# Hybrid layer: gated state-space scan, dilated attention, output projection, gated embedding

A Trainium2 kernel in Tile, and a series of changes to it. Each change is traced through the code, then its result is given.

The kernel splits fp32 operands into high and low parts, so that `mm3` forms each product from three matmuls into a PSUM bank, and weights stream through `load_w` into, by default, eight slots per tag. The state-space loop runs nine iterations: `kern_build` and `table` prepare factors on VectorE and GpSimd, `kern_pe`, `scan_pe` and `ssm_out` run on TensorE, and ScalarE copies banks out and applies Gelu. `fill` draws gate steps from one generator between these parts, and `ssm_store` transposes finished `ygt` tiles and stores them to DRAM. Attention then works block by block with a row extreme, Exp, transposing DMAs and a gate read back from `sa_s`, followed by the projections. Tile accesses are ordered by the framework's semaphores and slot releases, while `T.held` and the `AH.last` chain hold matmuls, transposes and the activations issued through `AH` to code order in the state-space loop.

## The inputs

The reference program's inputs, by name, type and shape:

~~~text
x: float32 [1, 1024, 1024]
p: float32 [1, 1, 1024, 256]
mix_norm: float32 [1, 1024]
w_in: float32 [1, 1024, 3072]
q_norm: float32 [1, 64]
k_norm: float32 [1, 64]
lambda_re: float32 [1, 32, 64]
lambda_im: float32 [1, 32, 64]
log_dt: float32 [1, 32]
b_re: float32 [1, 32, 64, 16]
b_im: float32 [1, 32, 64, 16]
c_re: float32 [1, 32, 16, 64]
c_im: float32 [1, 32, 16, 64]
d_skip: float32 [1, 512]
w_glu: float32 [1, 512, 512]
b_glu: float32 [1, 512]
w_out: float32 [1, 1024, 1024]
ple_norm: float32 [1, 1024]
w_ple_gate: float32 [1, 1024, 1024]
w_ple_proj: float32 [1, 256, 1024]
~~~

## The kernel

This version passes the check below. Parts that the changes do not touch are left out, as marked.

~~~python
import math
from contextlib import ExitStack
import numpy as np
import concourse.bass as bass
import concourse.tile as tile
from concourse import mybir
from concourse._compat import with_exitstack
F32 = mybir.dt.float32
F32R = mybir.dt.float32r
F16 = mybir.dt.float16
I32 = mybir.dt.int32
AF = mybir.ActivationFunctionType
OP = mybir.AluOpType
AX = mybir.AxisListType
BANKS = {"big": 2, "s": 3, "t": 2, "pv": 1}
PSUM = bass.MemoryType.PSUM
DRAM = bass.MemoryType.DRAM
AHEAD = 3000
WARM = 5
XA = 1
MX = "S"
GL = "QV"
GLA = "Q"
UE = "QV"
SB2 = "QQQQQQQV"
GA = 1
GB = ("big", "s", "big", "s")
LASTC = ((0, 512), (512, 768), (768, 1024))
FP = 1000
FRP = 1000
RY = "V"
F7 = "s"
HOLD = (0, 1, 4, 5)
BO = (0, 1, 2, 3, 4, 5, 6, 7)
NA = (0, 1)
YP = (1000, 1000)
SE = "VVVVVQV"
XC = 512
RAW = (3, 2)
LE = ["Q"] * 3 + ["QV"] * 5
HE = ["V"] * 3 + ["AV"] * 5
EY = "QVQVQVQV"
LG = "QV"
LO = {"s": "QV", "a": "QV"}
LP = {"s": 3000, "a": 3000}
EM = "VVVV"
EG = "QQQQ"
EA = "QQ"
ATT = 300
GS = (1, 1, 1, 1, 1, 0, 0, 0)
VS = (1, 1, 1, 1, 1, 1, 1, 1)
VB = ("big", "big", "t", "big", "big", "big", "big", "big")
QB = ("big", "s", "big", "s")
VG = ((0, 1), (2,), (3,), (4,), (5,), (6,), (7,))
OS = (2,) * 8 + (3,) * 8
PB = {"prb": (2, 2), "hl": (2, 2), "pt": (3, 2)}
SB = (2, 1, 1, 1, 4, 4, 4, 6)
P = 128
S = 1024
D = 1024
KT = 8
NB = 8
H = 8
G = 32
EPS = 1e-6
MAGIC = 12582912.0
PI3 = (3.140625, 9.67502593994140625e-4, 1.509957990978376432e-7)
LN2 = (0.693359375, -2.12194440e-4)
EXPC = (1.9875691500e-4, 1.3981999507e-3, 8.3334519073e-3, 4.1665795894e-2, 1.6666665459e-1, 5.0000001201e-1)
SINC = (-2.3818232621796236e-08, 2.752090403416347e-06, -0.00019840767713571623, 0.008333330181173016,
        -0.16666666597353905)
COSC = (1.9899310115715143e-09, -2.7524251492344324e-07, 2.480103449754998e-05, -0.001388888420340662,
        0.04166666648348895, -0.49999999997601074)
MULT = (1, 128, 8, 2, 256, 16, 4, 512, 32, 8, 64)
@with_exitstack
def hybrid_layer(ctx: ExitStack, tc: tile.TileContext, a: dict, dbg=None):
    nc = tc.nc
    V, Q = nc.vector, nc.gpsimd
    class T:
        held = False
        @staticmethod
        def matmul(*args, **kw):
            i = nc.tensor.matmul(*args, **kw)
            if T.held:
                tc.keep_in_program_order(i)
        @staticmethod
        def transpose(*args, **kw):
            i = nc.tensor.transpose(*args, **kw)
            if T.held:
                tc.keep_in_program_order(i)
    E = {"Q": Q, "V": V}
    class AH:
        @staticmethod
        def activation(*args, **kw):
            i = nc.scalar.activation(*args, **kw)
            if AH.held:
                if AH.last is not None:
                    tc.add_manual_dep(i.ins, AH.last.name, mybir.DependencyInfo(
                        mybir.DependencyClass.NoSync, mybir.DependencyReason.DATA), reason="order")
                AH.last = i.ins
            return i
        held, last = False, None
        dma_start = staticmethod(nc.scalar.dma_start)
    A = AH
    cp = ctx.enter_context(tc.tile_pool(name="cp", bufs=1))
    ps = ctx.enter_context(tc.tile_pool(name="ps", bufs=2, space=PSUM))
    dr = ctx.enter_context(tc.tile_pool(name="dr", bufs=1, space=DRAM))
    def bank(tag, name, shape=(P, 512)):
        return ps.tile(list(shape), F32, tag=tag, name=name, bufs=BANKS[tag])
    def const(name, shape, src):
        t = cp.tile(list(shape), F32, name=name)
        nc.sync.dma_start(t, src)
        return t
    def bcast_rows(ap, n):
        return ap.unsqueeze(0).to_broadcast([P, n])
    u_s = dr.tile([4, 8, P, P], F32, name="u_s")
    k_s = dr.tile([512, 240], F32, name="k_s")
    sg_s = dr.tile([512, S], F32, name="sg_s")
    sa_s = dr.tile([NB, P, 512], F32, name="sa_s")
    yg_s = dr.tile([512, S], F32, name="yg_s")
    h_s = dr.tile([D, S], F32, name="h_s")
    def mm3(o, lh, ll, rh, rl, first, last):
        T.matmul(o, lh, rh, start=first, stop=False)
        T.matmul(o, lh, rl, start=False, stop=False)
        T.matmul(o, ll, rh, start=False, stop=last)
    def rsqrt(pool, v, shape, tag, steps=3):
        y = pool.tile(list(shape), I32, tag=tag + "y", name=tag + "y")
        t = pool.tile(list(shape), F32, tag=tag + "t", name=tag + "t")
        V.tensor_scalar(y, v.bitcast(I32), 1, None, op0=OP.logical_shift_right)
        V.tensor_scalar(y, y, -1.0, float(0x5F3759DF), op0=OP.mult, op1=OP.add)
        f = y.bitcast(F32)
        for _ in range(steps):
            V.tensor_tensor(t, f, f, op=OP.mult)
            V.scalar_tensor_tensor(t, t, -0.5, v, op0=OP.mult, op1=OP.mult)
            V.scalar_tensor_tensor(f, t, 1.5, f, op0=OP.add, op1=OP.mult)
        return f
    ident = cp.tile([P, P], F32, name="ident")
    wp = ctx.enter_context(tc.tile_pool(name="wp", bufs=4, side="right"))
    rp = ctx.enter_context(tc.tile_pool(name="rp", bufs=2, side="right"))
    ph1 = ExitStack()
    rawp = [ph1.enter_context(tc.tile_pool(name="raw1", bufs=RAW[0], side="right"))]
    xp = ph1.enter_context(tc.tile_pool(name="xp", bufs=1, side="right"))
    mixn = xp.tile([P, KT], F32, name="mixn")
    MQ = {"Q": Q, "A": A, "S": nc.sync}
    ones = cp.tile([P, 1], F32, name="ones")
    warm = cp.tile([P, 1], F32, name="warm")
    with tc.high_priority(offset=2 * AHEAD):
# ... lines 148 to 151 left out
        for _ in range(WARM):
            T.matmul(wt_, ones.to_broadcast([P, P]), ones.to_broadcast([P, 256]), start=True, stop=True)
    sp = ExitStack()
    s1 = sp.enter_context(tc.tile_pool(name="s1", bufs=1))
    wbp = sp.enter_context(tc.tile_pool(name="wbp", bufs=2))
    def load_w(pool, src, k, c0, tagp="w", gain=None, nbuf=8, lo="QV", pri=AHEAD):
        with tc.high_priority(offset=pri):
            return load_w_(pool, src, k, c0, tagp, gain, nbuf, lo)
    def load_w_(pool, src, k, c0, tagp, gain, nbuf, lo_on):
        raw = rawp[0].tile([P, 512], F32, tag="wr", name=f"{tagp}r{k}_{c0}")
        nc.sync.dma_start(raw, src[k * P:(k + 1) * P, c0:c0 + 512])
        th, tl = ("pg", "pg") if tagp == "pg" else (tagp + "h", tagp + "l")
        hi = pool.tile([P, 512], F32R, tag=th, name=f"{tagp}h{k}_{c0}", bufs=nbuf)
        lo = pool.tile([P, 512], F32R, tag=tl, name=f"{tagp}l{k}_{c0}", bufs=nbuf)
        if gain is None:
            nc.scalar.activation(hi, raw, AF.Copy)
            E[lo_on[k % len(lo_on)]].tensor_tensor(lo, raw, hi.bitcast(F32), op=OP.subtract)
        else:
            A.activation(hi, raw, AF.Copy, scale=gain)
            V.scalar_tensor_tensor(lo, raw, gain, hi.bitcast(F32), op0=OP.mult, op1=OP.subtract)
        return hi, lo
    xps = [ph1.enter_context(tc.tile_pool(name=f"x{k}", bufs=1, side="right")) for k in range(KT)]
    xh = [xps[k].tile([P, S], F32R, name=f"xh{k}") for k in range(KT)]
    xl = [xps[k].tile([P, S], F32R, name=f"xl{k}") for k in range(KT)]
    rrp = ExitStack()
    rr = rrp.enter_context(tc.tile_pool(name="rr", bufs=1, side="right"))
    rrow = rr.tile([P, S], F32, name="rrow")
    xrp = ExitStack()
    xq = xrp.enter_context(tc.tile_pool(name="xq", bufs=1, side="right"))
    ss = xq.tile([P, S], F32, name="ss")
    col = cp.tile([P, 3 * NB], F32, name="col")
    rcol, rsq_, vcol = col[:, 0:NB], col[:, NB:2 * NB], col[:, 2 * NB:3 * NB]
    def stats_cols(ss, name, out_col):
        t = bank("t", name + "c", (P, NB))
        for b in range(NB):
            T.matmul(t[:, b:b + 1], ss[:, b * P:(b + 1) * P], ones, start=True, stop=True)
        V.tensor_scalar(vcol, t, 1.0 / D, EPS, op0=OP.mult, op1=OP.add)
        r = rsqrt(cp, vcol, [P, NB], "rs")
        V.tensor_copy(out_col, r)
    def stats_rows(name, out_col, out_row):
        for n in range(2):
            m = bank("t", f"{name}r{n}")
            for b in range(4):
                T.matmul(m[:, b * P:(b + 1) * P], out_col[:, 4 * n + b:4 * n + b + 1].to_broadcast([P, P]),
                         ident, start=True, stop=True)
            V.tensor_copy(out_row[:, n * 512:(n + 1) * 512], m)
    wu = []
    acc = [bank(("big", "big", "s", "s", "s", "pv")[j], f"u{j}") for j in range(6)]
    for k in range(KT):
        xr = xq.tile([P, S], F32, tag="xr", name=f"xr{k}", bufs=4)
# ... lines 202 to 225 left out
    uraw = [xq.tile([P, S], F32, tag="xr", name=f"uraw{f}", bufs=4) for f in range(4)]
# ... lines 227 to 240 left out
    def feat_tile(w, f, n, tag, name):
        o = bank(tag, name)
        c = slice(n * 512, (n + 1) * 512)
        for k in range(KT):
            mm3(o, w[k][0][:, f * P:(f + 1) * P], w[k][1][:, f * P:(f + 1) * P],
                xh[k][:, c], xl[k][:, c], k == 0, k == KT - 1)
        return o
    def ev(name, shape=(P, 512)):
        return rp.tile(list(shape), F32, tag="ev", name=name, bufs=4)
    def wa(name, shape, dt=F32):
        return rp.tile(list(shape), dt, tag="wa", name=name, bufs=2)
    def wb(name, shape, dt=F32):
        return wbp.tile(list(shape), dt, tag="wb", name=name, bufs=2)
    def tok_tiles(w, bs, names, tag):
        os_ = [bank(tag, name) for name in names]
        for k in range(KT):
            for o, b in zip(os_, bs):
                c = slice(b * P, (b + 1) * P)
                mm3(o, xh[k][:, c], xl[k][:, c], w[k][0], w[k][1], k == 0, k == KT - 1)
        return os_
# ... lines 261 to 282 left out
    def gate_out():
        gt_, f, n = gated.pop(0)
        A.activation(gt_, gt_, AF.Silu)
        A.dma_start(sg_s[f * P:(f + 1) * P, n * 512:(n + 1) * 512], gt_)
    gates_ = gates()
    def fill(n=1):
        for _ in range(n):
            next(gates_, None)
# ... lines 291 to 293 left out
    def p16(name):
        return s1.tile([P, G, 16], F32, tag="p16", name=name, bufs=9)
    def par(name, shape, src):
        t = p16(name) if len(shape) == 3 else s1.tile(list(shape), F32, name=name)
        for hf in range(2):
            nc.sync.dma_start(t[hf * 64:(hf + 1) * 64], src)
        return t
    lre = par("lre", [P, G], a["lambda_re"])
    lim = par("lim", [P, G], a["lambda_im"])
    ldt = s1.tile([P, G], F32, name="ldt")
# ... lines 304 to 308 left out
    dsk = s1.tile([P, 4], F32, name="dsk")
    nc.sync.dma_start(dsk, a["d_skip"])
    eye16 = s1.tile([P, 16], F32, name="eye16")
    nc.sync.dma_start(eye16, a["eye16"])
    sgn = s1.tile([P, 1], F32, name="sgn")
    V.memset(sgn[0:64], 1.0)
    V.memset(sgn[64:128], -1.0)
    mvec = s1.tile([P, 11], F32, name="mvec")
    for i_, m in enumerate(MULT):
        Q.memset(mvec[:, i_:i_ + 1], float(m))
    pa, pb = (s1.tile([P, 34, G], F32, name=n) for n in ("pa", "pb"))
# ... lines 320 to 327 left out
    def tmp(shape=(P, G), dt=F32, tag=None, bufs=12):
        cnt[0] += 1
        return s1.tile(list(shape), dt, tag=tag or "tmp", name=f"tmp{cnt[0]}", bufs=bufs)
    def named(n, shape=(P, G)):
        return s1.tile(list(shape), F32, name=n)
    def tt(o, x, y, op):
        V.tensor_tensor(o, x, y, op=op)
        return o
    def ts(o, x, s, op, s2_=None, op2=None):
        if op2 is None:
            V.tensor_scalar(o, x, s, None, op0=op)
        else:
            V.tensor_scalar(o, x, s, s2_, op0=op, op1=op2)
        return o
    def stt(o, x, s, y, op, op2):
        V.scalar_tensor_tensor(o, x, s, y, op0=op, op1=op2)
        return o
# ... lines 345 to 366 left out
    def half_turns(k, x):
        ts(k, x, 1.0 / math.pi, OP.mult, MAGIC, OP.add)
        return ts(k, k, MAGIC, OP.subtract)
    def reduced(o, k, x):
        for c in PI3:
            x = stt(o, k, -c, x, OP.mult, OP.add)
        return o
    kf = half_turns(tmp(), th)
    r = reduced(tmp(), kf, th)
    def wide(n):
        return p16(n).rearrange("p g c -> p (g c)")[:, 0:11 * G].rearrange("p (m g) -> p m g", m=11)
# ... lines 378 to 417 left out
    def bc(x, n):
        return x.unsqueeze(2).to_broadcast([P, G, n])
# ... lines 420 to 427 left out
    def turned(xa, xb, ya, yb, i, n, shape):
        mre, mim = (x[:, i:i + n].unsqueeze(2).to_broadcast(shape) for x in (mcs, msn))
        w = [p16(f"pw{i}{j}").rearrange("p g c -> p (g c)")[:, 0:n * shape[2] * G].rearrange(
            "p (s m g) -> p s m g", s=n, g=G) for j in range(2)]
        tt(ya, xa, mre, OP.mult)
        tt(w[0], xb, mim, OP.mult)
        tt(ya, ya, w[0], OP.add)
        tt(yb, xb, mre, OP.mult)
        tt(w[1], xa, mim, OP.mult)
        tt(yb, yb, w[1], OP.subtract)
    def sets(x):
        return x[:, 0:27].rearrange("p (s i) g -> p s i g", s=3)
    va, vb = sets(pa), sets(pb)
    for j, m in enumerate((1, 2, 4)):
        turned(va[:, :, 0:m], vb[:, :, 0:m], va[:, :, m:2 * m], vb[:, :, m:2 * m], 3 * j, 3, [P, 3, m, G])
    turned(*(x[:, a_:a_ + 8].unsqueeze(1) for a_ in (18, 26) for x in (pa, pb)), 10, 1, [P, 1, 8, G])
    ts(pa[0:64, 8], mcs[0:64, 9], 1.0, OP.mult)
    ts(pa[64:128, 8], msn[64:128, 9], -1.0, OP.mult)
    ts(pb[0:64, 8], msn[0:64, 9], -1.0, OP.mult)
    ts(pb[64:128, 8], mcs[64:128, 9], -1.0, OP.mult)
    def rows(x, i, n, gs):
        return x[:, i:i + n, gs].rearrange("p i g -> p g i")
    fill(3)
    for f in range(4):
        ust = [s1.tile([P, 4, P], F32, tag="ust", name=f"ust{f}{e}", bufs=3) for e in range(2)]
        for n in range(2):
            o = uraw[f][:, n * 512:(n + 1) * 512]
            v5 = "p (b c e h) -> p e c b h"
            ov, rv = (t_.rearrange(v5, b=4, c=4, e=2) for t_ in (o, rrow[:, n * 512:(n + 1) * 512]))
            for e in range(2):
              with tc.high_priority(offset=AHEAD):
                E[UE[e]].tensor_tensor(ust[e][:, :, n * 64:(n + 1) * 64].rearrange("p c (b h) -> p c b h", b=4),
                                ov[:, e], rv[:, e], op=OP.mult)
        for e in range(2):
            nc.sync.dma_start(u_s[f, 4 * e:4 * e + 4].rearrange("j p k -> p j k"), ust[e])
    xrp.close()
    s2 = sp.enter_context(tc.tile_pool(name="s2", bufs=2))
    kz = s1.tile([P, 240], F32, name="kz")
    bmt = [s1.tile([P, 320], F32, name=f"bm{j}") for j in range(2)]
    bm = [t_[:, 0:256].rearrange("p (j x) -> p j x", x=64) for t_ in bmt]
    bmd = [t_.rearrange("p (j x) -> p j x", x=80)[:, :, 0:16] for t_ in bmt]
    Q.memset(kz, 0.0)
    for j in range(2):
        Q.memset(bmt[j], 0.0)
    def q4(name, shape=(P, 4, P), tag="tt", bufs=SB[7]):
        return s2.tile(list(shape), F32, tag=tag, name=name, bufs=bufs)
    def over_l(x, n):
        return x.unsqueeze(3).to_broadcast([P, 4, n, 16])
    def over_c(x, n):
        return x.unsqueeze(2).to_broadcast([P, 4, n, 16])
    def kern_build(i):
        f, h2 = divmod(i, 2)
        gs = slice(4 * i, 4 * i + 4)
        nm = f"_{f}{h2}"
        g = q4("g" + nm, (P, 4, 8, 16), "g", SB[2])
        w = q4("gw" + nm, (P, 4, 9, 16), "cw", SB[3])
        Q.tensor_tensor(g, over_l(rows(pa, 0, 8, gs), 8), over_c(ba[:, gs], 8), op=OP.mult)
        E[SE[0]].tensor_tensor(w[:, :, 0:8], over_l(rows(pb, 0, 8, gs), 8), over_c(bb[:, gs], 8), op=OP.mult)
        E[SE[1]].tensor_tensor(g, g, w[:, :, 0:8], op=OP.add)
        cpw = q4("cp" + nm, (P, 4, 9, 16), "cp", SB[4])
        w = q4("cw" + nm, (P, 4, 9, 16), "cw", SB[3])
        Q.tensor_tensor(cpw, over_l(rows(pa, 0, 9, gs), 9), over_c(cre[:, gs], 9), op=OP.mult)
        E[SE[2]].tensor_tensor(w, over_l(rows(pb, 0, 9, gs), 9), over_c(cim[:, gs], 9), op=OP.mult)
        E[SE[3]].tensor_tensor(cpw, cpw, w, op=OP.add)
        V.tensor_copy(bmd[h2], g[:, :, 0, :])
        return g, cpw
    def kern_pe(i, g, cpw):
        f, h2 = divmod(i, 2)
        nm = f"_{f}{h2}"
        fr = slice(f * P, (f + 1) * P)
        gp = bank("t", "gp" + nm)
        for j in range(4):
            T.transpose(gp[:, j * P:(j + 1) * P], g[:, j].rearrange("p l c -> p (l c)"), ident)
        gt = [q4(f"gt{ri}" + nm, (P, 4, P), "gt", SB[5]) for ri in range(2)]
        for ri in range(2):
            A.activation(gt[ri].rearrange("p g (u s) -> p g u s", u=2),
                         gp.rearrange("p (g s) -> p g s", g=4)[:, :, 64 * ri:64 * ri + 64].unsqueeze(2)
                         .to_broadcast([P, 4, 2, 64]), AF.Copy)
        if not h2:
            kps[f] = bank("pv", f"kp{f}")
        kp = kps[f]
        for j in range(4):
            T.matmul(kp[64 * h2:64 * h2 + 64, 0:P], bm[h2][:, j, :],
                     cpw[:, j, 0:8, :].rearrange("p l c -> p (l c)"), start=j == 0, stop=j == 3)
        if h2:
            stt(kz[:, 112:128], eye16, dsk[:, f:f + 1], kp[:, 0:16], OP.mult, OP.add)
            A.activation(kz[:, 128:240], kp[:, 16:P], AF.Copy)
            nc.sync.dma_start(k_s[fr], kz)
            wts[f] = s2.tile([P, 8, P], F32, tag="wt", name=f"wt{f}", bufs=SB[1])
            for jr in range(8):
                nc.sync.dma_start(wts[f][16 * jr:16 * jr + 16],
                                  k_s[fr, 16 * jr:16 * jr + P].rearrange("(g c) f -> c g f", c=16))
        return gt
    def ssm_inputs(f):
        ut = s2.tile([P, 8, P], F32, tag="ut", name=f"ut{f}", bufs=SB[0])
        nc.sync.dma_start(ut.rearrange("p g k -> p (g k)"), u_s[f].rearrange("j (c g) k -> (j c) (g k)", g=8))
        return ut
    def table(i):
        gs = slice(4 * i, 4 * i + 4)
        nm = f"_{i // 2}{i % 2}"
        tc_, tf = q4("tc" + nm, tag="e", bufs=SB[6]), q4("tf" + nm, tag="e", bufs=SB[6])
        def hi_(x):
            return rows(x, 9, 8, gs).unsqueeze(3).to_broadcast([P, 4, 8, 16])
        def lo_(x):
            return rows(x, 18, 16, gs).unsqueeze(2).to_broadcast([P, 4, 8, 16])
        def v4(x):
            return x.rearrange("p g (a b) -> p g a b", b=16)
        w = q4("ew" + nm)
        Q.tensor_tensor(v4(tc_), hi_(pa), lo_(pa), op=OP.mult)
        E[SE[4]].tensor_tensor(v4(w), hi_(pb), lo_(pb), op=OP.mult)
        E[SE[5]].tensor_tensor(tc_, tc_, w, op=OP.subtract)
        return tc_, tf
    def table_f(tc_, tf):
        A.activation(tf[0:64], tc_[64:128], AF.Copy, scale=-1.0)
        A.activation(tf[64:128], tc_[0:64], AF.Copy)
    def scan_pe(i, gt, ut):
        nm = f"_{i // 2}{i % 2}"
        uth = ut[:, 4 * (i % 2):4 * (i % 2) + 4]
        vp = [bank("s", f"vp{ri}" + nm) for ri in range(2)]
        for ri in range(2):
            for j in range(4):
                T.matmul(vp[ri][:, j * P:(j + 1) * P], gt[ri][:, j, :], uth[:, j, :], start=True, stop=True)
        return [x.rearrange("p (g k) -> p g k", g=4) for x in vp]
    def ssm_scan(i, vp3, tc_, tf, cpw):
        g0, nm = 4 * i, f"_{i // 2}{i % 2}"
        w, w2 = q4("w" + nm), q4("wf" + nm)
        tt(w, vp3[0], tc_, OP.mult)
        tt(w2, vp3[1], tf, OP.mult)
        E[SE[6]].tensor_tensor(w, w, w2, op=OP.add)
        y = q4("y" + nm)
        for j in range(4):
            V.tensor_tensor_scan(y[:, j, :], r8[:, g0 + j:g0 + j + 1].to_broadcast([P, P]), w[:, j, :], 0.0,
                                 op0=OP.mult, op1=OP.add)
        n = P - 1
        xs = []
        for t_, eng in ((tc_, V), (tf, V)):
            x = q4(f"xpv{len(xs)}" + nm)
            Q.memset(x[:, :, 0], 0.0)
            eng.tensor_tensor(x[:, :, 1:], y[:, :, 0:n], t_[:, :, 0:n], op=OP.mult)
            xs.append(x)
        return xs
    def ssm_cp(i, cpw):
        cpi = q4(f"cpi_{i // 2}{i % 2}", (P, 4, 8, 16), "cpi", 2)
        for hf in range(2):
            A.activation(cpi[64 * hf:64 * hf + 64], cpw[64:128, :, 1:9], AF.Copy)
        A.activation(cpw[64:128, :, 1:9], cpw[0:64, :, 1:9], AF.Copy)
        return cpi
    def ssm_out(f, h2, xpv, ygt, cpw, ut, wt):
        nm = f"_{f}{h2}"
        uth, wth = ut[:, 4 * h2:4 * h2 + 4], wt[:, 4 * h2:4 * h2 + 4]
        yp = bank("s", "yp" + nm)
        for j in range(4):
            o = yp[:, j * P:(j + 1) * P]
            T.matmul(o, uth[:, j, :], wth[:, j, :], start=True, stop=False)
            T.matmul(o, xpv[0][:, j, :], cpw[:, j, 1:9, :].rearrange("p l c -> p (l c)"), start=False, stop=False)
            T.matmul(o, xpv[1][:, j, :], xpv[2][:, j].rearrange("p l c -> p (l c)"), start=False, stop=True)
        for e in range(2):
            A.activation(ygt[e][:, :, 4 * h2:4 * h2 + 4, :].rearrange("p i g c -> p g i c"),
                         yp.rearrange("p (g i c) -> p g i c", g=4, i=8)[:, :, 4 * e:4 * e + 4], AF.Gelu)
    def ssm_store(f, ygt):
        fr = slice(f * P, (f + 1) * P)
        for e in range(2):
            yt = bank("t", f"yt{f}{e}")
            for c in range(4):
                T.transpose(yt[:, c * P:(c + 1) * P],
                            ygt[1 - e][:, 3 - c].rearrange("p g c -> p (g c)"), ident)
            yo = wb(f"yo{f}{e}", (P, 8, 4, 16))
            A.activation(yo.rearrange("p b c h -> p c b h"),
                         yt.rearrange("p (c b h) -> p c b h", c=4, b=8), AF.Copy)
            nc.sync.dma_start(
                yg_s[fr].rearrange("p (b c e h) -> p b c e h", b=8, c=4, e=2)[:, :, :, e, :], yo)
    kps, wts, ygt, xpv = {}, {}, {}, {}
    gcp = {i: kern_build(i) for i in range(2)}
    tabs = {0: table(0)}
    table_f(*tabs[0])
    inp = {0: ssm_inputs(0)}
    fill(2)
    gt = {0: kern_pe(0, *gcp[0])}
    AH.held = True
    fill()
    gt[1] = kern_pe(1, *gcp[1])
    for i in range(9):
        if i:
            xpv[i - 1].append(ssm_cp(i - 1, gcp[i - 1][1]))
        if i < 8:
            f = i // 2
            if i % 2 == 0 and f < 3:
                inp[f + 1] = ssm_inputs(f + 1)
            vp3 = scan_pe(i, gt[i], inp[f])
            if i % 2 == 1 and i > 1:
                ssm_store(f - 1, ygt[f - 1])
        fill()
        if i < 8:
            xpv[i] = ssm_scan(i, vp3, *tabs[i], gcp[i][1])
        if i + 2 < 8:
            gcp[i + 2] = kern_build(i + 2)
        if i + 1 < 8:
            tabs[i + 1] = table(i + 1)
        if i:
            f, h2 = divmod(i - 1, 2)
            if not h2:
                ygt[f] = [wa(f"ygt{f}{e}", (P, 4, 8, 16)) for e in range(2)]
            ssm_out(f, h2, xpv[i - 1], ygt[f], gcp[i - 1][1], inp[f], wts[f])
        if i < 1:
            fill()
        if i + 2 < 8:
            gt[i + 2] = kern_pe(i + 2, *gcp[i + 2])
        if i + 1 < 8:
            table_f(*tabs[i + 1])
    AH.held = False
    fill(16)
    T.held = False
    ssm_store(3, ygt[3])
    sp.close()
    rrp.close()
    kvp = ExitStack()
    at = kvp.enter_context(tc.tile_pool(name="at", bufs=1))
    ph2 = ExitStack()
    b2 = ph2.enter_context(tc.tile_pool(name="b2", bufs=2))
    b3, turn = [], {}
    def b2t(tag, name, shape, bufs, dt=F32):
        return b2.tile(list(shape), dt, tag=tag, name=name, bufs=bufs)
    def buf(tag, name, shape, dt=F32):
        turn[tag] = turn.get(tag, 0) + 1
        i = b3 and turn[tag] % sum(PB[tag]) >= PB[tag][0]
        return b3[0].tile(list(shape), dt, tag=tag, name=name, bufs=PB[tag][1]) if i else \
            b2t(tag, name, shape, PB[tag][0], dt)
    def halves(name):
        return buf("hl", name, (P, 10, P), F16)
    qh, ql, ks = (at.tile([P, H, S], F16, name=n) for n in ("qh", "ql", "ks"))
    gv = b2t("prb", "gv", (P, 64), PB["prb"][0])
    vc = at.tile([P, 4, H, 2, 64], F16, name="vc")
    gq, gk = ev("gq", (P, 64)), ev("gk", (P, 64))
    nc.sync.dma_start(gq, bcast_rows(a["q_norm"], 64))
    nc.sync.dma_start(gk, bcast_rows(a["k_norm"], 64))
    gc = cp.tile([P, 4], F32, name="gc")
# ... lines 664 to 673 left out
    def per_head(x):
        return x.unsqueeze(2).to_broadcast([P, 8, 64])
    for which, c0 in (("q", 0), ("k", 512)):
        w = [load_w(wp, a["w_in"], k, c0) for k in range(KT)]
        for bp in range(4):
            ms = rp.tile([P, 2, 8], F32, tag="ms", name=f"ms{which}{bp}")
# ... lines 680 to 697 left out
            for b in (2 * bp, 2 * bp + 1):
# ... lines 699 to 708 left out
                else:
                    hl = halves(f"{which}{b}")[:, 0:8]
                    A.activation(hl[:, :, 0:64], raw, AF.Copy)
                    tt(hl[:, :, 64:128], raw, hl[:, :, 0:64], OP.subtract)
                    nc.sync.dma_start(ks[:, :, c], hl, transpose=True)
    ma, ms_ = {}, {}
    def split(hi, lo, src, eng=Q):
        A.activation(hi, src, AF.Copy)
        eng.tensor_tensor(lo, src, hi.bitcast(F32), op=OP.subtract)
    def mdense(b, n):
        return mask[:, (3 - b) * P:(3 - b + n) * P]
    def mfar(b):
        return mask[:, 4 * P + (7 - b) * 32:4 * P + (7 - b) * 32 + P]
    dense_kb = {0: (0, 1), 1: (0, 2), 2: (0, 3), 3: (0, 4), 4: (3, 5), 5: (4, 6), 6: (4, 7), 7: (4, 8)}
    def far_scores(far, b, hd):
        for qq, st_ in ((qh, True), (ql, False)):
            for c in range(4):
                T.matmul(far[32 * c:32 * c + 32], qq[:, hd, b * P + 32 * c:b * P + 32 * c + 32],
                         ks[:, hd, 0:512].rearrange("p (b q) -> p b q", q=P)[:, :, 32 * c:32 * c + 32],
                         start=st_, stop=not st_, tile_position=(0, 32 * c))
    def attention():
        held = []
        def output(b):
            n, at_ = b // 4, atok.pop(b)
            tp = bank("t", f"at{b}").rearrange("p (r t) -> p r t", t=P)
            for j in range(4):
                T.transpose(tp[:, j], at_[:, j], ident)
            if n not in ma:
                ma[n] = quad(f"mah{n}"), quad(f"mal{n}")
            split(*(t_[:, b % 4] for t_ in ma[n]), tp.rearrange("p r t -> p (r t)"), V)
        atok, gates_of = {}, {}
        for i_, b in enumerate(BO):
            k0, k1 = dense_kb[b]
            n, nf = k1 - k0, int(b >= 4)
            nt, m = n + nf, {0: 4, 1: 2}.get(b, 1)
            st = b2t("st", f"st{b}", (P, 24), 2)
            mx, mf, dn = (st[:, 8 * j:8 * j + 8] for j in range(3))
            pv = bank("pv", f"pv{b}").rearrange("p (h d) -> p h d", d=64)
            first = True
            def row_min(hd, out, sc, msk, init, acc_):
                V.tensor_tensor_reduce(out, sc, msk, gm, init, op0=OP.add, op1=OP.min, accum_out=acc_[:, hd:hd + 1])
            gates_of[b] = b2t("ga", f"ga{b}", (P, 8, 64), GA)
            nc.sync.dma_start(gates_of[b].rearrange("p h d -> p (h d)"), sa_s[b])
            for h0 in range(0, H, m):
                pr_ = buf("prb", f"p{b}{h0}", (P, 5, P))
                sc = bank("s", f"sc{b}{h0}")
                if b == 7 and h0 % 4 == 0:
                    far7 = bank(F7, f"far{b}{h0}")
                    for j in range(4):
                        far_scores(far7[:, j * P:(j + 1) * P], b, h0 + j)
                elif nf and b < 7:
                    far_scores(sc[:, n * P:nt * P], b, h0)
                for i in range(m):
                    for qq, st_ in ((qh, True), (ql, False)):
                        T.matmul(sc[:, i * n * P:(i + 1) * n * P], qq[:, h0 + i, b * P:(b + 1) * P],
                                 ks[:, h0 + i, k0 * P:k1 * P], start=st_, stop=not st_)
                if nf:
                    far = far7[:, h0 % 4 * P:(h0 % 4 + 1) * P] if b == 7 else sc[:, n * P:nt * P]
                    row_min(h0, pr_[:, 0], far, mfar(b), 3.3e38, mf)
                for i in range(m):
                    hc = slice(h0 + i, h0 + i + 1)
                    pb_ = pr_[:, i * nt:(i + 1) * nt]
                    row_min(h0 + i, pb_[:, nf:nt].rearrange("p a b -> p (a b)"), sc[:, i * n * P:(i + 1) * n * P],
                            mdense(n - 1, n), mf[:, hc] if nf else 3.3e38, mx)
                    A.activation(pb_, pb_, AF.Exp, bias=mx[:, hc], scale=-1.0, accum_out=dn[:, hc])
                na = m * nt
                hl = halves(f"hl{b}{h0}")
# ... lines 776 to 780 left out
                pt = buf("pt", f"pt{b}{h0}", (P, 10, P), F16)
                nc.sync.dma_start(pt[:, 0:2 * na], hl[:, 0:2 * na], transpose=True)
                for i in range(m):
                    hd = h0 + i
                    end = hd == H - 1
                    for j in range(n):
                        for lp, lv in ((0, 0), (0, 1), (1, 0)):
                            T.matmul(pv[:, hd], pt[:, nf + i * nt + j + na * lp, :], vv[:, k0 + j, hd, lv, :],
                                     start=first, stop=end and not nf and j == n - 1 and lp == 1)
                            first = False
                    if nf:
                        for lp, lv in ((0, 0), (0, 1), (1, 0)):
                            for c in range(4):
                                T.matmul(pv[32 * c:32 * c + 32, hd], pt[:, na * lp, 32 * c:32 * c + 32],
                                         vc[:, c, hd, lv, :], start=False, stop=end and lp == 1,
                                         tile_position=(0, 32 * c))
                if h0 + m < H:
                    yield
            if i_ not in HOLD:
                for b_ in list(atok):
                    output(b_)
            V.reciprocal(dn, dn)
            ts(dn, dn, isv, OP.mult)
            gl = gates_of.pop(b)
            Q.tensor_tensor(gl, gl, dn.unsqueeze(2).to_broadcast([P, 8, 64]), op=OP.mult)
            atok[b] = wa(f"atok{b}", (P, 4, P))
            tt(atok[b].rearrange("p r (h d) -> p (r h) d", d=64), pv, gl, OP.mult)
            if i_ not in HOLD:
                output(b)
            yield
    att = attention()
    def step(n):
        for _ in range(n):
            with tc.high_priority(offset=ATT):
                next(att, None)
    vv = at.tile([P, NB, H, 2, 64], F16, name="vv")
    sc_ = cp.tile([P, 12 + NB], F32, name="vscale")
    fro, sv, isv, rv = sc_[:, 0:8], sc_[:, 8:9], sc_[:, 9:10], sc_[:, 12:12 + NB]
    w = [load_w(wp, a["w_in"], k, 1024) for k in range(KT)]
    for k in range(KT):
        with tc.high_priority(offset=FRP):
            A.activation(ev(f"fro{k}"), w[k][0].bitcast(F32), AF.Square, scale=mixn[:, k:k + 1], accum_out=fro[:, k:k + 1])
    with tc.high_priority(offset=AHEAD):
        V.tensor_reduce(sc_[:, 10:11], fro, axis=AX.X, op=OP.add)
        fp = bank("t", "fp", (P, 1))
        T.matmul(fp, ones.to_broadcast([P, P]), sc_[:, 10:11], start=True, stop=True)
        V.tensor_copy(sc_[:, 11:12], fp)
        sr = rsqrt(cp, sc_[:, 11:12], [P, 1], "rs", 0)
        ts(sv, sr, 1024.0, OP.mult)
        V.reciprocal(isv, sv)
        ts(rv, rcol, sv, OP.mult)
    for g in VG:
      for b, o in zip(g, tok_tiles(w, g, [f"v{b}" for b in g], VB[g[0]])):
# ... lines 834 to 843 left out
    rawp[0] = ctx.enter_context(tc.tile_pool(name="raw2", bufs=RAW[1], side="right"))
    mpx = ExitStack()
    mp = mpx.enter_context(tc.tile_pool(name="mp", bufs=6, side="right"))
    b3.append(ph2.enter_context(tc.tile_pool(name="b3", bufs=2, side="right")))
    def quad(name):
        return mp.tile([P, 4, 512], F32R, tag="mx", name=name, bufs=6)
    def ld(name):
        return ev(name)
    bg = cp.tile([P, 4], F32, name="bg")
# ... lines 853 to 863 left out
    for n in range(2):
        c = slice(n * 512, (n + 1) * 512)
        ms_[n] = quad(f"msh{n}"), quad(f"msl{n}")
        for f in range(4):
# ... lines 868 to 883 left out
            step(GS[4 * n + f])
    def out_proj(part, src, scale, done):
        w = {}
        for sec in range(2):
# ... lines 888 to 909 left out
    def spill(f, n, c, xr):
        nc.sync.dma_start(h_s[f * P:(f + 1) * P, c], xr)
# ... lines 912 to 915 left out
    hp = ctx.enter_context(tc.tile_pool(name="hp", bufs=1))
    ssb = hp.tile([P, S], F32, name="ssb")
    plen = hp.tile([P, KT], F32, name="plen")
    nc.sync.dma_start(plen, a["ple_norm"])
    hh_ = [hp.tile([P, S], F32R, name=f"hh{k}") for k in range(KT)]
    hl_ = [hp.tile([P, S], F32R, name=f"hl{k}") for k in range(KT)]
    def finish(f, n, c, xr):
        A.activation(hh_[f][:, c], xr, AF.Copy)
        tt(hl_[f][:, c], xr, hh_[f].bitcast(F32)[:, c], OP.subtract)
        if f == 0:
            A.activation(ssb[:, c], xr, AF.Square)
        else:
            A.activation(xr, xr, AF.Square)
            E[SB2[f]].tensor_tensor(ssb[:, c], ssb[:, c], xr, op=OP.add)
    out_proj("a", h_s, 1.0, finish)
    rrow = hp.tile([P, S], F32, name="rrow2")
    mpx.close()
    ep = ctx.enter_context(tc.tile_pool(name="ep", bufs=24, side="right"))
    def page(name, dt=F32R):
        return ep.tile([P, 512], dt, tag="pg", name=name, bufs=24)
# ... lines 936 to 951 left out
            def proj():
                for n in range(2):
                    es.append(bank("t", f"pe{f}{n}"))
                    for k in range(2):
                        mm3(es[n], wq[k][0][:, fs], wq[k][1][:, fs], *pp[k, n], k == 0, k == 1)
            def gate(os_, cs):
                for k in range(KT):
                    for o, c in zip(os_, cs):
                        mm3(o[:, 0:c.stop - c.start], w[k][0][:, fs], w[k][1][:, fs], hh_[k][:, c], hl_[k][:, c],
                            k == 0, k == KT - 1)
            def store(o, c):
                n, d, m = c.start // 512, slice(c.start % 512, (c.stop - 1) % 512 + 1), c.stop - c.start
                hs, gt_ = (page(f"{x}{f}{c.start}", F32)[:, 0:m] for x in ("hs", "gg"))
                Q.tensor_tensor(hs, hh_[f].bitcast(F32)[:, c], hl_[f].bitcast(F32)[:, c], op=OP.add)
                tt(gt_, o[:, 0:m], rrow[:, c], OP.mult)
                A.activation(gt_, gt_, AF.Sigmoid)
                tt(gt_, es[n][:, d], gt_, OP.mult)
                (V if last else Q).tensor_tensor(gt_, gt_, hs, op=OP.add)
                nc.sync.dma_start(a["out"][f * P:(f + 1) * P, c], gt_)
# ... lines 971 to 984 left out
def _tokens(x):
    f = x.shape[1]
    y = np.asarray(x).reshape(8, 16, 2, 4, f)[:, :, ::-1, ::-1, :]
    return np.ascontiguousarray(y.transpose(4, 0, 3, 2, 1).reshape(f, S))
def _untokens(y):
    f = y.shape[0]
    x = np.asarray(y).reshape(f, 8, 4, 2, 16).transpose(1, 4, 3, 2, 0)[:, :, ::-1, ::-1, :]
    return np.ascontiguousarray(x.reshape(S, f))
def _w_in_columns():
    n = np.arange(3072)
    n[2048:2560] = n[2048:2560].reshape(4, 8, 16).transpose(0, 2, 1).reshape(512)
    return n
# ... lines 997 to 1001 left out
    def lnn(dl):
        n = ((dl >= 0) & (dl <= 128)).astype(int) + ((dl >= 0) & (dl % 4 == 0) & (dl <= 512)) \
            + ((dl >= 0) & (dl % 16 == 0) & (dl <= 2048))
        return np.where(n > 0, np.log(np.maximum(n, 1)), neg).astype(np.float32)
# ... lines 1006 to 1014 left out
def _layout(inputs):
    i = {k: np.asarray(v) for k, v in inputs.items()}
    c = np.ascontiguousarray
    def cols(v):
        return c(v.reshape(-1, P).T)
    return {
        "x": _tokens(i["x"][0]),
        "p": _tokens(i["p"][0, 0]),
        "mix_norm": cols(i["mix_norm"][0]),
        "ple_norm": cols(i["ple_norm"][0]),
        "b_glu": cols(i["b_glu"][0]),
        "w_in": c(i["w_in"][0][:, _w_in_columns()]),
        "w_glu": c(i["w_glu"][0]),
        "w_out": c(i["w_out"][0]),
        "w_ple_gate": c(i["w_ple_gate"][0]),
        "w_ple_proj": c(i["w_ple_proj"][0]),
        "q_norm": c(i["q_norm"][0]),
        "k_norm": c(i["k_norm"][0]),
        "lambda_re": c(i["lambda_re"][0].T),
        "lambda_im": c(i["lambda_im"][0].T),
        "log_dt": c(i["log_dt"][0]),
        "b_re": c(i["b_re"][0].transpose(1, 0, 2)),
        "b_im": c(i["b_im"][0].transpose(1, 0, 2)),
        "c_re": c(i["c_re"][0].transpose(2, 0, 1)),
        "c_im": c(i["c_im"][0].transpose(2, 0, 1)),
        "d_skip": c(i["d_skip"][0].reshape(4, P).T),
        "ident": np.eye(P, dtype=np.float32),
        "eye16": c(np.tile(np.eye(16, dtype=np.float32), (8, 1))),
        "mask": _mask(),
    }
def kernel(**inputs):
    import concourse.bacc as bacc
    from concourse.bass_utils import run_bass_kernel_spmd
    nc = bacc.Bacc("TRN2", target_bir_lowering=False, num_devices=1, dynamic_dma_scratch_size=512)
    arrays, aps = {}, {}
    for name, v in _layout(inputs).items():
        arrays[f"in_{name}"] = v
        aps[name] = nc.dram_tensor(f"in_{name}", v.shape, mybir.dt.from_np(v.dtype), kind="ExternalInput").ap()
    aps["out"] = nc.dram_tensor("out_t", (D, S), F32, kind="ExternalOutput").ap()
    with tile.TileContext(nc, schedule_with_timeline_sim=True) as tc:
        hybrid_layer(tc, aps)
    r = run_bass_kernel_spmd(nc, [arrays], core_ids=[0])
    return _untokens(r.results[0]["out_t"])[None]
~~~

## The check

Each version is built for the chip and then run in the instruction-level simulator with its race detector on. The run must end, and the outputs must be finite and agree with the reference within bounds. A version can fail by a data race (a PSUM bank conflict among them), a semaphore race, a deadlock, NaN or inf, wrong values, a read of memory that it has not written, or a refusal by the build. The simulator fills memory that was never written with NaN and refuses most reads of bytes that still belong to an earlier tile. Tile gives a tile its slot at its first write; tiles of one tag take their slots in the order in which the code first writes them, while other ready work may be reordered; a deadlock over slots is found when the kernel is built.

## Change 1, to the kernel above

This one passes the check and is taken as given; a later change starts from it.

~~~diff
--- before.py
+++ after.py
@@ -164,7 +164,7 @@
         hi = pool.tile([P, 512], F32R, tag=th, name=f"{tagp}h{k}_{c0}", bufs=nbuf)
         lo = pool.tile([P, 512], F32R, tag=tl, name=f"{tagp}l{k}_{c0}", bufs=nbuf)
         if gain is None:
-            nc.scalar.activation(hi, raw, AF.Copy)
+            A.activation(hi, raw, AF.Copy)
             E[lo_on[k % len(lo_on)]].tensor_tensor(lo, raw, hi.bitcast(F32), op=OP.subtract)
         else:
             A.activation(hi, raw, AF.Copy, scale=gain)
~~~

## Change 2, on top of change 1

~~~diff
--- before.py
+++ after.py
@@ -75,7 +75,7 @@
 @with_exitstack
 def hybrid_layer(ctx: ExitStack, tc: tile.TileContext, a: dict, dbg=None):
     nc = tc.nc
-    V, Q = nc.vector, nc.gpsimd
+    V, A, Q = nc.vector, nc.scalar, nc.gpsimd
     class T:
         held = False
         @staticmethod
@@ -89,19 +89,6 @@
             if T.held:
                 tc.keep_in_program_order(i)
     E = {"Q": Q, "V": V}
-    class AH:
-        @staticmethod
-        def activation(*args, **kw):
-            i = nc.scalar.activation(*args, **kw)
-            if AH.held:
-                if AH.last is not None:
-                    tc.add_manual_dep(i.ins, AH.last.name, mybir.DependencyInfo(
-                        mybir.DependencyClass.NoSync, mybir.DependencyReason.DATA), reason="order")
-                AH.last = i.ins
-            return i
-        held, last = False, None
-        dma_start = staticmethod(nc.scalar.dma_start)
-    A = AH
     cp = ctx.enter_context(tc.tile_pool(name="cp", bufs=1))
     ps = ctx.enter_context(tc.tile_pool(name="ps", bufs=2, space=PSUM))
     dr = ctx.enter_context(tc.tile_pool(name="dr", bufs=1, space=DRAM))
@@ -536,10 +523,9 @@
         Q.tensor_tensor(v4(tc_), hi_(pa), lo_(pa), op=OP.mult)
         E[SE[4]].tensor_tensor(v4(w), hi_(pb), lo_(pb), op=OP.mult)
         E[SE[5]].tensor_tensor(tc_, tc_, w, op=OP.subtract)
-        return tc_, tf
-    def table_f(tc_, tf):
         A.activation(tf[0:64], tc_[64:128], AF.Copy, scale=-1.0)
         A.activation(tf[64:128], tc_[0:64], AF.Copy)
+        return tc_, tf
     def scan_pe(i, gt, ut):
         nm = f"_{i // 2}{i % 2}"
         uth = ut[:, 4 * (i % 2):4 * (i % 2) + 4]
@@ -599,11 +585,9 @@
     kps, wts, ygt, xpv = {}, {}, {}, {}
     gcp = {i: kern_build(i) for i in range(2)}
     tabs = {0: table(0)}
-    table_f(*tabs[0])
     inp = {0: ssm_inputs(0)}
     fill(2)
     gt = {0: kern_pe(0, *gcp[0])}
-    AH.held = True
     fill()
     gt[1] = kern_pe(1, *gcp[1])
     for i in range(9):
@@ -614,8 +598,6 @@
             if i % 2 == 0 and f < 3:
                 inp[f + 1] = ssm_inputs(f + 1)
             vp3 = scan_pe(i, gt[i], inp[f])
-            if i % 2 == 1 and i > 1:
-                ssm_store(f - 1, ygt[f - 1])
         fill()
         if i < 8:
             xpv[i] = ssm_scan(i, vp3, *tabs[i], gcp[i][1])
@@ -632,9 +614,8 @@
             fill()
         if i + 2 < 8:
             gt[i + 2] = kern_pe(i + 2, *gcp[i + 2])
-        if i + 1 < 8:
-            table_f(*tabs[i + 1])
-    AH.held = False
+        if i % 2 == 1 and i > 1:
+            ssm_store(i // 2 - 1, ygt[i // 2 - 1])
     fill(16)
     T.held = False
     ssm_store(3, ygt[3])
~~~

The `AH` wrapper and its ordering go, `table_f` is folded into `table`, and the first three `ssm_store` calls move to the end of their iterations. Two things are to be checked: whether `ssm_store` can free the two `wa` slots of `ygt[f - 1]` although `ssm_out` writes `ygt[f]` earlier in the code, and whether the `tf` writes find free `e` slots at their earlier place.

At `i` equal to 3, `ssm_out` opens `ygt[1]`. Its Gelus need both `wa` slots, which hold `ygt[0]` until the transposes of `ssm_store(0, ...)`, now coded at the end of that iteration. Ahead of these on TensorE stand the `ssm_out` matmuls, whose one new slot is a `yp` bank, and `kern_pe(5, ...)`. Of the two `t` banks, `gp` takes one and `yt00` the other; `yt01` follows once the two `gt` copies have emptied `gp`. Those copies use `gt` slots already read by `scan_pe(3, ...)`, and with `AH` gone no edge puts them behind the waiting Gelus. The transposes run, `ygt[0]` is released, and the Gelus follow. The same counts apply at 5; at 7 no `kern_pe` call is left, so no `gp` takes a `t` bank ahead of the transposes.

Tag `e` has four slots, two per table. `table(i + 1)` takes the pair of table `i - 1`, last read in `ssm_scan(i - 1, ...)`, one iteration earlier. Its last `tc_` write waits for `ew`, whose turn in `tt` comes after the `xpv` tiles of `i`; at worst it waits for the two tiles that `ssm_out` for `i - 1` frees. That call reads no new `tf`, so nothing waits in a circle.

Verdict: it passes the check.

Result: the version passed the check.

## Change 3, on top of change 2

~~~diff
--- before.py
+++ after.py
@@ -450,12 +450,10 @@
     xrp.close()
     s2 = sp.enter_context(tc.tile_pool(name="s2", bufs=2))
     kz = s1.tile([P, 240], F32, name="kz")
-    bmt = [s1.tile([P, 320], F32, name=f"bm{j}") for j in range(2)]
-    bm = [t_[:, 0:256].rearrange("p (j x) -> p j x", x=64) for t_ in bmt]
-    bmd = [t_.rearrange("p (j x) -> p j x", x=80)[:, :, 0:16] for t_ in bmt]
+    bm = [s1.tile([P, 4, 64], F32, name=f"bm{j}") for j in range(2)]
     Q.memset(kz, 0.0)
     for j in range(2):
-        Q.memset(bmt[j], 0.0)
+        Q.memset(bm[j], 0.0)
     def q4(name, shape=(P, 4, P), tag="tt", bufs=SB[7]):
         return s2.tile(list(shape), F32, tag=tag, name=name, bufs=bufs)
     def over_l(x, n):
@@ -476,7 +474,8 @@
         Q.tensor_tensor(cpw, over_l(rows(pa, 0, 9, gs), 9), over_c(cre[:, gs], 9), op=OP.mult)
         E[SE[2]].tensor_tensor(w, over_l(rows(pb, 0, 9, gs), 9), over_c(cim[:, gs], 9), op=OP.mult)
         E[SE[3]].tensor_tensor(cpw, cpw, w, op=OP.add)
-        V.tensor_copy(bmd[h2], g[:, :, 0, :])
+        for j in range(4):
+            A.activation(bm[h2][:, j, 16 * j:16 * j + 16], g[:, j, 0, :], AF.Copy)
         return g, cpw
     def kern_pe(i, g, cpw):
         f, h2 = divmod(i, 2)
~~~

The padded `bmt` tiles and their views become plain `[P, 4, 64]` tiles `bm`, and four ScalarE copies replace the one strided `V.tensor_copy` in `kern_build`. Two things are to be checked: whether the four copies fill exactly the columns that `bmd[h2]` addressed, with zeros elsewhere, and whether they are ordered after the matmuls of `kern_pe(i - 2)` and before those of `kern_pe(i)` that read `bm[h2]`.

`bmd` viewed the 320 columns of `bmt` as four runs of 80 and kept the first 16 of each: flat columns 0, 80, 160 and 240 onward. Through the 64-wide view `bm`, column 80j is block j, column 16j. The new copies write `bm[h2][:, j, 16 * j:16 * j + 16]`, the same four places, from the same `g[:, j, 0, :]`. `Q.memset(bm[j], 0.0)` clears all 256 columns beforehand, and no later line writes the others, so they stay zero.

`bm[h2]` is one tile for every `i` of that parity. The readers for `i - 2` are the `kp` matmuls in `kern_pe(i - 2, ...)`, coded before `kern_build(i)`; matmul j reads block j, which includes the 16 columns copy j overwrites. The framework records that access, so each copy waits for the earlier matmul, and matmul j of `kern_pe(i, ...)` waits for copy j. For the second build, `g` has one slot and waits for the transposes in `kern_pe(0, ...)`. Those need `g` of build 0, `ident` and a `t` bank, none of which depends on `bm[1]`.

Verdict: it passes the check.

Result: the version passed the check.

## Change 4, on top of change 2

~~~diff
--- before.py
+++ after.py
@@ -428,15 +428,15 @@
     for j, m in enumerate((1, 2, 4)):
         turned(va[:, :, 0:m], vb[:, :, 0:m], va[:, :, m:2 * m], vb[:, :, m:2 * m], 3 * j, 3, [P, 3, m, G])
     turned(*(x[:, a_:a_ + 8].unsqueeze(1) for a_ in (18, 26) for x in (pa, pb)), 10, 1, [P, 1, 8, G])
-    ts(pa[0:64, 8], mcs[0:64, 9], 1.0, OP.mult)
-    ts(pa[64:128, 8], msn[64:128, 9], -1.0, OP.mult)
-    ts(pb[0:64, 8], msn[0:64, 9], -1.0, OP.mult)
-    ts(pb[64:128, 8], mcs[64:128, 9], -1.0, OP.mult)
+    A.activation(pa[0:64, 8], mcs[0:64, 9], AF.Copy)
+    A.activation(pa[64:128, 8], msn[64:128, 9], AF.Copy, scale=-1.0)
+    A.activation(pb[0:64, 8], msn[0:64, 9], AF.Copy, scale=-1.0)
+    A.activation(pb[64:128, 8], mcs[64:128, 9], AF.Copy, scale=-1.0)
     def rows(x, i, n, gs):
         return x[:, i:i + n, gs].rearrange("p i g -> p g i")
     fill(3)
     for f in range(4):
-        ust = [s1.tile([P, 4, P], F32, tag="ust", name=f"ust{f}{e}", bufs=3) for e in range(2)]
+        ust = [ev(f"ust{f}{e}", (P, 4, P)) for e in range(2)]
         for n in range(2):
             o = uraw[f][:, n * 512:(n + 1) * 512]
             v5 = "p (b c e h) -> p e c b h"
@@ -450,12 +450,10 @@
     xrp.close()
     s2 = sp.enter_context(tc.tile_pool(name="s2", bufs=2))
     kz = s1.tile([P, 240], F32, name="kz")
-    bmt = [s1.tile([P, 320], F32, name=f"bm{j}") for j in range(2)]
-    bm = [t_[:, 0:256].rearrange("p (j x) -> p j x", x=64) for t_ in bmt]
-    bmd = [t_.rearrange("p (j x) -> p j x", x=80)[:, :, 0:16] for t_ in bmt]
+    bm = [s1.tile([P, 4, 64], F32, name=f"bm{j}") for j in range(2)]
     Q.memset(kz, 0.0)
     for j in range(2):
-        Q.memset(bmt[j], 0.0)
+        Q.memset(bm[j], 0.0)
     def q4(name, shape=(P, 4, P), tag="tt", bufs=SB[7]):
         return s2.tile(list(shape), F32, tag=tag, name=name, bufs=bufs)
     def over_l(x, n):
@@ -476,7 +474,8 @@
         Q.tensor_tensor(cpw, over_l(rows(pa, 0, 9, gs), 9), over_c(cre[:, gs], 9), op=OP.mult)
         E[SE[2]].tensor_tensor(w, over_l(rows(pb, 0, 9, gs), 9), over_c(cim[:, gs], 9), op=OP.mult)
         E[SE[3]].tensor_tensor(cpw, cpw, w, op=OP.add)
-        V.tensor_copy(bmd[h2], g[:, :, 0, :])
+        for j in range(4):
+            A.activation(bm[h2][:, j, 16 * j:16 * j + 16], g[:, j, 0, :], AF.Copy)
         return g, cpw
     def kern_pe(i, g, cpw):
         f, h2 = divmod(i, 2)
@@ -546,18 +545,16 @@
                                  op0=OP.mult, op1=OP.add)
         n = P - 1
         xs = []
-        for t_, eng in ((tc_, V), (tf, V)):
+        for t_, eng in ((tc_, V), (tf, Q)):
             x = q4(f"xpv{len(xs)}" + nm)
             Q.memset(x[:, :, 0], 0.0)
             eng.tensor_tensor(x[:, :, 1:], y[:, :, 0:n], t_[:, :, 0:n], op=OP.mult)
             xs.append(x)
-        return xs
-    def ssm_cp(i, cpw):
-        cpi = q4(f"cpi_{i // 2}{i % 2}", (P, 4, 8, 16), "cpi", 2)
+        cpi = q4("cpi" + nm, (P, 4, 8, 16), "cpi", 2)
         for hf in range(2):
             A.activation(cpi[64 * hf:64 * hf + 64], cpw[64:128, :, 1:9], AF.Copy)
         A.activation(cpw[64:128, :, 1:9], cpw[0:64, :, 1:9], AF.Copy)
-        return cpi
+        return xs[0], xs[1], cpi
     def ssm_out(f, h2, xpv, ygt, cpw, ut, wt):
         nm = f"_{f}{h2}"
         uth, wth = ut[:, 4 * h2:4 * h2 + 4], wt[:, 4 * h2:4 * h2 + 4]
@@ -586,13 +583,10 @@
     gcp = {i: kern_build(i) for i in range(2)}
     tabs = {0: table(0)}
     inp = {0: ssm_inputs(0)}
-    fill(2)
     gt = {0: kern_pe(0, *gcp[0])}
     fill()
     gt[1] = kern_pe(1, *gcp[1])
     for i in range(9):
-        if i:
-            xpv[i - 1].append(ssm_cp(i - 1, gcp[i - 1][1]))
         if i < 8:
             f = i // 2
             if i % 2 == 0 and f < 3:
@@ -610,15 +604,14 @@
             if not h2:
                 ygt[f] = [wa(f"ygt{f}{e}", (P, 4, 8, 16)) for e in range(2)]
             ssm_out(f, h2, xpv[i - 1], ygt[f], gcp[i - 1][1], inp[f], wts[f])
-        if i < 1:
+            if h2:
+                ssm_store(f, ygt[f])
+        if i < 2:
             fill()
         if i + 2 < 8:
             gt[i + 2] = kern_pe(i + 2, *gcp[i + 2])
-        if i % 2 == 1 and i > 1:
-            ssm_store(i // 2 - 1, ygt[i // 2 - 1])
     fill(16)
     T.held = False
-    ssm_store(3, ygt[3])
     sp.close()
     rrp.close()
     kvp = ExitStack()
@@ -728,8 +721,6 @@
             first = True
             def row_min(hd, out, sc, msk, init, acc_):
                 V.tensor_tensor_reduce(out, sc, msk, gm, init, op0=OP.add, op1=OP.min, accum_out=acc_[:, hd:hd + 1])
-            gates_of[b] = b2t("ga", f"ga{b}", (P, 8, 64), GA)
-            nc.sync.dma_start(gates_of[b].rearrange("p h d -> p (h d)"), sa_s[b])
             for h0 in range(0, H, m):
                 pr_ = buf("prb", f"p{b}{h0}", (P, 5, P))
                 sc = bank("s", f"sc{b}{h0}")
@@ -782,10 +773,8 @@
                     output(b_)
             V.reciprocal(dn, dn)
             ts(dn, dn, isv, OP.mult)
-            gl = gates_of.pop(b)
-            Q.tensor_tensor(gl, gl, dn.unsqueeze(2).to_broadcast([P, 8, 64]), op=OP.mult)
             atok[b] = wa(f"atok{b}", (P, 4, P))
-            tt(atok[b].rearrange("p r (h d) -> p (r h) d", d=64), pv, gl, OP.mult)
+            tt(atok[b].rearrange("p r (h d) -> p (r h) d", d=64), pv, dn.unsqueeze(2).to_broadcast([P, 8, 64]), OP.mult)
             if i_ not in HOLD:
                 output(b)
             yield
@@ -1026,7 +1015,7 @@
 def kernel(**inputs):
     import concourse.bacc as bacc
     from concourse.bass_utils import run_bass_kernel_spmd
-    nc = bacc.Bacc("TRN2", target_bir_lowering=False, num_devices=1, dynamic_dma_scratch_size=512)
+    nc = bacc.Bacc("TRN2", target_bir_lowering=False, num_devices=1, dynamic_dma_scratch_size=1024)
     arrays, aps = {}, {}
     for name, v in _layout(inputs).items():
         arrays[f"in_{name}"] = v
~~~

Several copies change engine, `ust` moves to `ev`, `ssm_cp` joins `ssm_scan`, `fill` and `ssm_store` calls move, attention's `gates_of` load and product go, and the DMA scratch doubles. Two things are to be checked: whether `atok[b]` still carries every factor the reference requires, including `sa_s[b]`, and whether each `ust` tile gets an `ev` slot whose earlier readers do not depend on it.

In the version it starts from, `sa_s[b]`, 128 by 512 gate values, is loaded into `gates_of[b]`. `gl` is multiplied by `dn`, and `atok[b]` becomes `pv` times `gl`. There `dn` is the reciprocal of the softmax sum times `isv`. The diff deletes the load and the `gl` product, and the new `tt` multiplies `pv` by the broadcast `dn` alone. The deleted load was the only printed reader of `sa_s`. `output` afterwards transposes `at_` and passes it to `split` into `ma[n]`, with no multiplication. `atok[b]` is normalised but lacks its gate, a separate factor for each element.

The eight `ust` tiles share four `ev` slots, and `[P, 4, P]` is as large as `[P, 512]`. Two products from `uraw` and `rrow` write each tile, and one `nc.sync.dma_start` in the same pass over `f` reads it. A later `ust` waits for an earlier tile's store, which needs no later `ust`, so among the `ust` tiles nothing waits in a circle.

The run can therefore end with finite, ordered data, while ungated attention values enter the output projection and the outputs are wrong.

Verdict: it gives wrong values.

Result: the version gave wrong values.

~~~text
output 0 (1, 1024, 1024): relative error 8.242e-01 (under 2e-2 is asked for); farthest at (0, 906, 462): 24.7806453704834 for 166.9725341796875
~~~
